# A change to a kernel

A Trainium2 kernel in raw Bass. Each change is traced through the code before it is run; then its result is given, and at the end why.

## The inputs

From the reference program:

~~~python
D_MODEL = 2048
BATCH = 1
SEQ = 256
DEPTH = 1
N_MIXERS = 4
MEM_LEN = 256
RMS_EPS = 1e-6
NEG = -1e30
BIG = 1e30
SSD_EXPAND = 2
SSD_D_INNER = SSD_EXPAND * D_MODEL
SSD_HEAD_DIM = 64
SSD_N_HEADS = SSD_D_INNER // SSD_HEAD_DIM
SSD_N_GROUPS = 8
SSD_HPG = SSD_N_HEADS // SSD_N_GROUPS
SSD_D_STATE = 128
SSD_CONV = 4
SSD_CHUNK = 128
SSD_CONV_DIM = SSD_D_INNER + 2 * SSD_N_GROUPS * SSD_D_STATE
SSD_IN_DIM = SSD_D_INNER + SSD_CONV_DIM + SSD_N_HEADS
NSA_HEAD_DIM = 128
NSA_N_HEADS = D_MODEL // NSA_HEAD_DIM
NSA_KV_GROUPS = 4
NSA_HPG = NSA_N_HEADS // NSA_KV_GROUPS
NSA_KV_DIM = NSA_KV_GROUPS * NSA_HEAD_DIM
NSA_CMP_BLOCK = 32
NSA_CMP_STRIDE = 16
NSA_CMP_HIDDEN = 256
NSA_SLC_BLOCK = 64
NSA_TOPK = 16
NSA_N_LOCAL = 2
NSA_WINDOW = 512
NSA_Q_BLOCK = 64
NSA_WIN_Q_BLOCK = 128
NSA_IN_DIM = NSA_N_HEADS * NSA_HEAD_DIM + 6 * NSA_KV_DIM + 3 * NSA_N_HEADS
SGU_CHUNK = 128
SGU_WIDTH = 2 * D_MODEL
SGU_GROUPS = 8
SGU_GROUP_DIM = SGU_WIDTH // SGU_GROUPS
XA_HEADS = 4
def setup_inputs(seed=0):
    out = dict(first_inputs(seed))
    for name, value in second_inputs(seed + 1).items():
        if name != "x":
            out[name + "_2"] = value
    return out
def setup_inputs(seed=0):
    import zlib
    import numpy as np
    out = dict(_drawn_inputs(seed))
    spreads = {}
    factors = {'ffn_conv_b': 3.42,
     'kv_norm_g_2': 8.0,
     'fgate_b_2': 64.0,
     'norm1_g_2': 5.354,
     'norm2_g_2': 8.0,
     'conv_b_2': 8.0,
     'final_g_2': 7.958}
    for name, (base, spread) in spreads.items():
        noise = np.random.default_rng([zlib.crc32(name.encode()), seed]).standard_normal(out[name].shape)
        drawn = base * np.exp(spread * noise) if base else spread * noise
        out[name] = __import__('jax').numpy.asarray(drawn.astype(out[name].dtype))
    for name, factor in factors.items():
        out[name] = (out[name] * factor).astype(out[name].dtype)
    return out
~~~

## The kernel

This version passes the check below. Parts that the changes do not touch are left out, as marked.

~~~python
from contextlib import ExitStack
import numpy as np
import concourse.bass as bass
from concourse import mybir
F32 = mybir.dt.float32
F32R = mybir.dt.float32r
ALU = mybir.AluOpType
ACT = mybir.ActivationFunctionType
AX_X = mybir.AxisListType.X
P = 128
L = 256
TT = L // P
# ... lines 13 to 15 left out
NB = D // BLK
# ... lines 17 to 23 left out
CONV_CH = (DI + 2 * GROUPS * NST) // P
SSD_TAPS = 4
# ... lines 26 to 28 left out
FC = F // P
FB = F // BLK
FFN_TAPS = 3
# ... lines 32 to 118 left out
    use, n = {}, [0] * 4
    for name, i, b in order:
        use[name, i] = (b, n[b])
# ... lines 122 to 150 left out
def program(nc, I, out):
    with ExitStack() as ctx:
# ... lines 153 to 157 left out
        hT_hi, hT_lo = hT[:, :, 0, :], hT[:, :, 1, :]
# ... lines 159 to 257 left out
        PB = [ctx.enter_context(nc.psum_tensor(f"PB{k}", [P, BLK], F32)) for k in range(4)]
# ... lines 259 to 284 left out
        h_hi_done = sem("h_hi_done")
# ... lines 286 to 326 left out
        def col(name, k):
            return cols[:, bass.ds(k + COLS[name][0], 1)]
# ... lines 329 to 332 left out
        def keys(tt, causal=True):
# ... lines 334 to 358 left out
        def split_count(n, tt, b):
            if n in BY_GROUP:
                return 8 * t_idx(n) + 2 * b + tt + 1
            at = FIRST_TILE_ORDER.index(b) if tt == 0 and n in BY_TILE else b
            return 8 * t_idx(n) + 4 * tt + at + 1
# ... lines 364 to 487 left out
        def _(pool):
# ... lines 489 to 506 left out
            def branch_root(post, scale=None):
# ... lines 508 to 511 left out
                if scale is not None:
                    sc = scale[:, 1:2]
# ... lines 514 to 518 left out
                if scale is not None:
# ... lines 520 to 594 left out
                    n = keys(tt)
                    if i < AH:
                        base, own_part = score[:, tt, 0:n], skew[:, i, (1 + tt) * P - n:(1 + tt) * P][:, ::-1]
                    else:
                        base, own_part = mask[:, tt, 0:n], cum_rows[:, i - AH, 0:n]
                    ins = nc.gpsimd.tensor_tensor(head_bias[i % 2][:, ragged[tt]], base, own_part, ALU.add)
                ins.then_inc(bias_ready, 1)
            pool.wait_ge(skew_landed, 16)
            pool.wait_ge(score_ready, 1)
            in2_full(pool, "values", 3)
            for i in range(AH):
                biases(i)
            pool.wait_ge(bias_ready, AH)
            pool.wait_ge(cum_stored, 16)
            pool.dma_start(cum_rows, bass.AP(cum_d.tensor, 0, [[0, P], [L, BH], [1, L]])).then_inc(cum_landed, 16)
            pool.wait_ge(cum_landed, 16)
            for i in range(AH, MIX):
                biases(i)
            in2_full(pool, "pv", MIX - 1)
            pool.dma_start(xn_big, x_d.rearrange("p (a n) -> p a n", a=TT)).then_inc(x_back, 16)
            inverse_root(N_2)
            pool.wait_ge(ffn_mul, 2 * FB)
            load_gain(I["final_g_2"])
            inverse_root(N_FIN, (0,))
            pool.wait_ge(gain_landed, 64)
            for nb in (0, 1):
                pool.wait_ge(x_new, x_count(5, 1, nb))
                gain_bank(nc.gpsimd, nb).then_inc(gained_early, 1)
            inverse_root(N_FIN, (1,))
        @block.scalar
        def _(act):
            def hi(q, land, j, n=4 * BLK, land_sem=None, first=False):
                act.wait_ge(land_sem or raw_landed[j], land)
                if not first:
                    act.wait_ge(quad_used, q - 3 + j)
                dst, src = (w_hi[:, j, :], raw[:, j, :]) if n == 4 * BLK else (quad(w_hi, j, n), quad(raw, j, n))
                nc.scalar.activation(dst, src, ACT.Copy).then_inc(hi_ready, 1)
            def hi_unit(unit, n=4 * BLK, js=range(4), first=False):
                for j in js:
                    hi(4 * unit, landed(unit), j, n, None, first)
            def hi_bc(g, j):
                act.wait_ge(c_landed[j], g * 16 + 16)
                hi(g * 12 + 4 * U_SSD, g * 48 + landed(U_SSD), j, 2 * NST)
            def evac(q, pair, dst, norm, n=BLK, func=ACT.Copy, c0=0):
                act.wait_ge(rstd_done, nth(norm, TT - 1))
                act.wait_ge(quad_used, q + 4)
                for tt in range(TT):
                    ins = nc.scalar.activation(dst[:, tt, 0:n], PB[2 * pair + tt][:, c0:c0 + n], func, scale=rstd(norm)[:, tt:tt + 1])
                ins.then_inc(proj_evac, 1)
            def square(n, tt, src, scratch):
                nc.scalar.activation(scratch, src, ACT.Square, accum_out=ssq(n)[:, tt:tt + 1]).then_inc(sq_done, 1)
            def h_hi(n, tt, gain, k0, quads=None, banks=range(4)):
                for b in banks:
                    if quads is not None:
                        act.wait_ge(quad_used, quads + b)
                    bank, full, _, uses = h_bank(n, tt, b)
# ... lines 651 to 659 stand in the diff
                for j in js:
                    ready(j)
                    nc.scalar.activation(hT_hi[:, j, :], src[:, j, :], ACT.Copy).then_inc(xs_hi, 1)
            def down_rest(name):
                unit, _, n, src = DOWN[name]
                with nc.scalar.Fori(0, n - 1) as i:
                    for j in range(4):
                        hi(i * 4 + 4 * (unit + 1), i * 16 + landed(unit + 1), j)
                        nc.scalar.activation(hT_hi[:, j, :], chunk(src, i * 4 + (4 + j)), ACT.Copy).then_inc(xs_hi, 1)
            def square_bank(n, tt, nb, src, scratch, each=None):
                k = tt * NB + nb
                ins = nc.scalar.activation(scratch[:, tt, nb * BLK:(nb + 1) * BLK], src, ACT.Square, accum_out=ssq_parts[:, k:k + 1])
                if nb == NB - 1:
                    ins.then_inc(sq_done, 1)
                elif each is not None:
                    ins.then_inc(each, 1)
            def square_sums(post, k, unit, tt, banks=range(NB)):
                for nb in banks:
                    acc_landed(act, k, unit, tt, nb)
                    square_bank(post, tt, nb, acc[tt][nb][:, :], xn_big, bank_squared)
            def square_residual(n, k, tt, scratch):
                for nb in range(NB):
                    act.wait_ge(x_new, x_count(k, tt, nb))
                    square_bank(n, tt, nb, xt[:, tt, nb * BLK:(nb + 1) * BLK], scratch)
            def after_down(unit, post, n, k, gain, k0, scratch=xn_big):
                if post is not None:
                    square_sums(post, k, unit, 0)
                hi_unit(unit, js=(0, 1))
                h_hi(n, 0, gain, k0, None, FIRST_TILE_ORDER[0:1])
                hi_unit(unit, js=(2,))
                if post is not None:
                    square_sums(post, k, unit, 1, (0,))
                act.wait_ge(quad_used, 4 * unit - 1)
                h_hi(n, 0, gain, k0, None, FIRST_TILE_ORDER[1:2])
                if post is not None:
                    square_sums(post, k, unit, 1, (1, 2, 3))
                act.wait_ge(quad_used, 4 * unit)
                h_hi(n, 0, gain, k0, None, FIRST_TILE_ORDER[2:3])
                hi_unit(unit, js=(3,))
                h_hi(n, 0, gain, k0, None, FIRST_TILE_ORDER[3:4])
                square_residual(n, k, 0, scratch)
                h_hi(n, 1, gain, k0, None, (0, 1))
                square_residual(n, k, 1, scratch)
                h_hi(n, 1, gain, k0, None, (2, 3))
            def hi_bcd(j):
                act.wait_ge(c_landed[j], 16)
                act.wait_ge(dt_landed[j], 16)
                hi(4 * U_SSD, landed(U_SSD), j, BCD, None, True)
            load_rows(act, True)
            act.wait_ge(pool_own, 2)
            nc.scalar.activation(mx[:, 0:1], ones[:, 0:1], ACT.Copy)
            for j in range(4):
                hi_bcd(j)
                if j == 0:
                    act.wait_ge(cols_ready, 1)
                for tt in range(TT):
# ... lines 716 to 726 left out
            def decays(g):
                act.wait_ge(diff_ready, g + 1)
                nc.scalar.activation(x[:, 0:2048], x[:, 0:2048], ACT.Exp).then_inc(decay_ready, 1)
            def states_out(uses):
                act.wait_ge(tf[0], uses)
                nc.scalar.activation(states, T[0][:, :], ACT.Copy).then_inc(te[0], 1)
            def y_out(g, after):
                for b in range(2):
                    act.wait_ge(tf[2 + b], after * 2 + tb[2 + b])
                    for c in range(2):
                        k = g * 4 + (2 * b + c)
                        ins = nc.scalar.activation(chunk(bigc, k), T2[2 + b][:, c, :], ACT.Copy, scale=col("ssd_norm_g", k))
                    ins.then_inc(te[2 + b], 1)
            def half_low(q, pair, dst):
                act.wait_ge(quad_used, q)
                for f in range(2):
                    ins = nc.scalar.activation(dst[:, f, :], PB[2 * pair + f][:, L:2 * L], ACT.Copy)
                ins.then_inc(ssd_low, 1)
            def group(g, prev, nxt):
                q = g * 12 + 4 * U_SSD
                land = lambda k: g * 48 + landed(U_SSD + k)
                def hi_next(j):
                    if nxt:
                        hi_bc(g + 1, j)
                    else:
                        hi(4 * U_WOUT, landed(U_WOUT), j)
                if prev:
                    for j in range(4):
                        hi(q + 4, land(1), j)
                    half_low(q + 4, 0, u_bc)
                    states_out(t0_states(g - 1) + 1)
                else:
                    hi(q + 4, land(1), 0)
                    for tt in range(TT):
                        square(N_X, tt, xt[:, tt, :], xn_big[:, tt, :])
                    hi(q + 4, land(1), 1)
                    time_steps_out()
                    hi(q + 4, land(1), 2)
                    time_steps_exp()
                    hi(q + 4, land(1), 3)
                    hi(q + 8, land(2), 0)
                    half_low(q + 6, 1, u_xs[:, 0:2, :])
                    act.wait_ge(cols_ready, 2)
                    act.wait_ge(exp_asked, 2)
                    nc.scalar.activation(dte, dte, ACT.Exp).then_inc(exp_done, 1)
                    nc.scalar.activation(eacs, acs[:, 1, :], ACT.Exp).then_inc(exp_done, 1)
                if prev:
                    hi(q + 8, land(2), 0)
                    half_low(q + 6, 1, u_xs[:, 0:2, :])
                hi(q + 8, land(2), 1)
                if prev:
                    act.wait_ge(bc_scaled, g)
                    act.wait_ge(tf[1], t1_from(g - 1) + 1)
                else:
                    act.wait_ge(tf[0], tb[0] + 1)
                for k in range(2):
                    c = g + (32 + 8 * k)
                    ins = nc.scalar.activation(bc[:, k, :], u_bc[:, k, :] if prev else T2[0][:, k, :], ACT.Identity, bias=col("ssd_conv_b", c),
                                               scale=col("ssd_conv_w", c + (SSD_TAPS - 1) * CONV_CH))
                ins.then_inc(bc_tap, 1)
                hi(q + 8, land(2), 2)
                if prev:
                    act.wait_ge(bc_tapped, g)
                else:
                    act.wait_ge(te[0], tb[0] + 1)
                nc.scalar.activation(big[:, 10240:10752], big[:, 10240:10752], ACT.Silu).then_inc(bc_ready, 1)
                if prev:
                    y_out(g - 1, g)
                hi(q + 8, land(2), 3)
                half_low(q + 8, 0, u_xs[:, 2:4, :])
                hi_next(0)
                act.wait_ge(xs_scaled, g + 1)
                for k in range(4):
                    c = g * 4 + k
                    ins = nc.scalar.activation(xc[:, k, :], u_xs[:, k, :], ACT.Identity, bias=col("ssd_conv_b", c),
                                               scale=col("ssd_conv_w", c + (SSD_TAPS - 1) * CONV_CH))
                ins.then_inc(xs_tap, 1)
                if nxt:
                    decays(g)
                    hi_next(1)
                else:
# ... lines 808 to 820 stand in the diff
            group(GROUPS - 1, True, False)
            states_out(t0_states(GROUPS - 1) + 1)
            y_out(GROUPS - 1, GROUPS)
            act.wait_ge(te[3], tb[3] + 2 * GROUPS)
            down_rest("wout")
            after_down(U_XQ, N_P1, N_H1, 1, "norm_pre", KC)
            def hi_mem(b):
                for tt in range(TT):
                    h_hi(N_MEM, tt, "norm_mem", 0, 4 * U_XQ + 1, (b,))
            def square_mem():
                for tt in range(TT):
                    for k, half_ in enumerate(mem_cols[tt]):
                        at = TT * tt + k
                        act.wait_ge(mem_landed[tt], 32)
                        ins = nc.scalar.activation(xn_big[:, tt, k * 1024:(k + 1) * 1024], half_, ACT.Square, accum_out=ssq_parts[:, at:at + 1])
                    ins.then_inc(sq_done, 1)
            for j in range(3):
                hi_unit(U_K, js=(j,))
                hi_mem(j)
            hi_unit(U_K, js=(3,))
            evac(4 * U_XQ, 0, u2[:, 0], N_H1, XW)
            hi_mem(3)
            hi_unit(U_V, js=(0,))
            square_mem()
            hi_unit(U_V, js=(1, 2))
            evac(4 * U_K, 1, u2[:, 1], N_MEM, XW)
            hi_unit(U_V, js=(3,))
            def exps(k, p, src, then, causal=True):
                par = k % 2
                for tt in range(TT):
                    n = keys(tt, causal)
                    ins = nc.scalar.activation(p[par][:, tt, 0:n], src(tt)[:, 0:n], ACT.Exp,
                                               bias=mx[:, 2 * par + tt:2 * par + tt + 1],
                                               accum_out=den[:, 2 * par + tt:2 * par + tt + 1])
                ins.then_inc(then, 1)
            def xa_exps(h):
                act.wait_ge(s_max, h + 1)
                if h >= 2:
                    xa_full(act, h - 2, 2)
                exps(h, prob, lambda tt: T2[2 + h % 2][:, tt, :], te[2 + h % 2], False)
            def prob_out(h):
                b = h % 2
                xa_full(act, b, 2 + h // 2)
                nc.scalar.activation(probT[h], T[b][:, :], ACT.Copy).then_inc(te[b], 1)
            hi_unit(U_XO, js=(0,))
            for h in (0, 1):
                xa_exps(h)
            hi_unit(U_XO, js=(1,))
            for h in (0, 1):
                prob_out(h)
            for h in (2, 3):
                xa_exps(h)
            hi_unit(U_XO, js=(2,))
            evac(4 * U_V, 0, xa_v, N_MEM, XW)
            for h in (2, 3):
                prob_out(h)
# ... lines 877 to 881 left out
            def ffn(n, norm, down_name):
# ... lines 883 to 885 left out
                def conv(i, dst, src, c0, tap):
                    for k in range(4):
                        c = i * 4 + k
                        ins = nc.scalar.activation(dst(c, k), src(k), ACT.Identity, bias=col(cb, c + c0),
                                                   scale=col(cw, c + (c0 + (FFN_TAPS - 1) * 2 * FC)))
                    ins.then_inc(tap, 1)
                def low_out(q, banks, dst):
                    act.wait_ge(quad_used, q + 4)
                    for f in range(4):
                        ins = nc.scalar.activation(dst[:, f, :], banks[f][:, L:2 * L], ACT.Copy)
# ... lines 896 to 913 left out
                def pair(i, first=False, last=False):
# ... lines 915 to 920 left out
                    if first:
                        evac(q, 0, u2[:, 0], norm)
# ... lines 923 to 955 left out
            def unit_low(k, a):
# ... lines 957 to 961 left out
                for f in range(2):
                    ins = nc.scalar.activation(staged(k)[:, 2 * a + f, :], PB[2 * a + f][:, L:2 * L], ACT.Copy)
# ... lines 964 to 970 left out
            def in2_copy(name, i, dst, src, func=ACT.Copy, scale=1.0):
                in2_full(act, name, i)
                nc.scalar.activation(dst, src, func, scale=scale).then_inc(te[in2_bank(name, i)], 1)
# ... lines 974 to 1001 left out
                        hi(4 * U_ODD, 48, j, ODD, odd_landed[j])
                    else:
                        hi_unit(U_IN2 + k + 1, js=(j,))
                    if k in HALVES:
                        if j % 2:
                            unit_low(k, j // 2)
                    elif j == 3:
                        unit_evac(k)
                        if U_IN2 + k == U_ODD:
                            odd_in()
                    attention(4 * k + j)
                    if 4 * k + j == S_FIRST:
                        down_first("wo2", lambda h: in2_taken(act, "pv", h))
            for h in range(MIX - LATE, MIX):
                in2_taken(act, "pv", h)
            down_rest("wo2")
            after_down(U_UP2, None, N_2, 4, "norm2_g_2", 0, tmp_big)
            ffn(2, N_2, "dn2")
            for tt in range(TT):
                square_residual(N_FIN, 5, tt, xn_big)
            act.wait_ge(gained_early, 2)
            act.wait_ge(rstd_done, nth(N_FIN, 1))
            s = slice(0, 2 * BLK)
            nc.scalar.activation(tmp_big[:, 1, s], tmp_big[:, 1, s], ACT.Copy, scale=rstd(N_FIN)[:, 1:2]).then_inc(scaled_out, 1)
            act.wait_ge(scaled_out, 1)
            act.dma_start(out[0, P:2 * P, s], tmp_big[:, 1, s]).then_inc(out_stored, 16)
        @block.tensor
        def _(pe):
            def bank_free(b, uses):
                if not isinstance(uses, int) or uses:
                    pe.wait_ge(te[b], uses)
            def up(q, pair, n, evac_before, after=None, norm=None, inside={}, entry=False):
                def products(j, tt, first=0, last=3, between={}):
                    wh, wl = quad(w_hi, j, n), quad(w_lo, j, n)
                    for c in range(4):
                        k = 4 * j + c
                        for t in tt:
                            o = PB[2 * pair + t][:, 0:n]
                            h, l = (a[:, k, t * P:(t + 1) * P] for a in (hT_hi, hT_lo))
                            nc.tensor.matmul(o, h, wh[:, c, :], start=(j == first and c == 0), stop=False)
                            nc.tensor.matmul(o, h, wl[:, c, :], start=False, stop=False)
                            ins = nc.tensor.matmul(o, l, wh[:, c, :], start=False, stop=(j == last and c == 3))
                            if (c, t) in between:
                                between[c, t]()
                        if c in between:
                            between[c]()
                    return ins
                by_tile = norm is not None and norm[0] in BY_TILE
                def split(tt, j):
                    _, _, empty, uses = h_bank(norm[0], tt, j)
                    pe.wait_ge(empty, uses + 1)
                by_quad = norm is not None and norm[0] in BY_GROUP
                if evac_before is not None:
                    pe.wait_ge(proj_evac, evac_before)
                if by_tile:
                    for j in FIRST_TILE_ORDER:
                        split(0, j)
                        pe.wait_ge(lo_ready, q + j + 1)
                        products(j, (0,), FIRST_TILE_ORDER[0], FIRST_TILE_ORDER[3],
                                 {1 + b: lambda b=b: norm_transposes(norm[0], norm[1], 1, (b,)) for b in range(2)}
                                 if j == FIRST_TILE_ORDER[3] else {})
                for j in range(4):
                    if by_quad:
                        split(0, j)
                    if entry and j == 0:
                        pe.wait_ge(lo_ready, q + 1)
                        products(0, (0,), between={1: inside[0]})
                        split(1, 0)
                        products(0, (1,)).then_inc(quad_used, 1)
                        continue
                    if norm is not None:
                        split(1, j)
                    if not by_tile:
                        pe.wait_ge(lo_ready, q + j + 1)
                    ins = products(j, (1,) if by_tile else (0, 1), between=inside.get(j, {}))
                    ins.then_inc(quad_used, 1)
                    if by_tile and j == 0:
                        norm_transposes(norm[0], norm[1], 1, (2, 3))
                    if after and j in after:
                        after[j]()
            def down(name, plan, then=None):
                unit, xi, n, _ = DOWN[name]
                def tile(j, tt, first, last, banks=range(NB)):
                    h, l = (t[:, j, tt * P:(tt + 1) * P] for t in (hT_hi, hT_lo))
                    for a, w in ((h, w_hi), (h, w_lo), (l, w_hi)):
                        for nb in banks:
                            ins = nc.tensor.matmul(acc[tt][nb][:, :], a, w[:, j, nb * BLK:(nb + 1) * BLK],
                                                   start=(first and j == 0 and a is h and w is w_hi),
                                                   stop=(last and j == 3 and a is l))
                    return ins
                def operands(q, xq, j):
                    pe.wait_ge(xs_lo, xq + j + 1)
                    pe.wait_ge(lo_ready, q + j + 1)
                def first_unit_in_parts(q, xq):
                    for part, (tt, banks, free, hooks) in enumerate(plan):
                        free()
                        for j in range(4):
                            if part == 0:
                                operands(q, xq, j)
                            ins = tile(j, tt, True, False, banks)
                            if part == len(plan) - 1:
                                ins.then_inc(quad_used, 1)
                            if j in hooks:
                                hooks[j]()
                def first_unit(q, xq, last):
                    for tt in range(TT):
                        for part, (banks, free, hooks) in enumerate(plan[tt]):
                            free()
                            for j in range(LAST_QUADS[tt] if last else 4):
                                if tt == 0 and part == 0:
                                    operands(q, xq, j)
                                ins = tile(j, tt, True, last, banks)
                                if tt == 1 and part == len(plan[tt]) - 1:
                                    ins.then_inc(quad_used, 1)
                                if j in hooks:
                                    hooks[j]()
                                if last and tt == 1:
                                    turn_first(j)
# ... lines 1120 to 1131 left out
                def turn_first(at):
                    if then is not None and at in FIRST_TILE_AT:
                        norm_transposes(then, xt, 0, (FIRST_TILE_AT[at],))
# ... lines 1135 to 1164 left out
            def norm_transposes(n, src, tt, banks=range(4)):
                for b in banks:
                    bank, full, empty, uses = h_bank(n, tt, b)
                    if uses:
                        pe.wait_ge(empty, uses)
                    pe.wait_ge(x_new, x_count(BY_TILE.index(n) + 1, tt, max(b, FIRST_TILE_BANK[b]) if tt == 0 else b))
                    for c in range(4):
                        k = 4 * b + c
                        ins = nc.tensor.transpose(bank[:, c * P:(c + 1) * P], src[:, tt, k * P:(k + 1) * P], ident[:, :])
                    ins.then_inc(full, 1)
            def turn_group(n, b):
                for tt in range(TT):
                    bank, full, empty, uses = h_bank(n, tt, b)
# ... lines 1178 to 1183 left out
                    for c in range(4):
                        k = 4 * b + c
                        part = xt[:, tt, k * P:(k + 1) * P] if n == N_X else mem_cols[tt][b // 2][:, k % 8 * P:(k % 8 + 1) * P]
                        ins = nc.tensor.transpose(bank[:, c * P:(c + 1) * P], part, ident[:, :])
# ... lines 1188 to 1237 left out
            def half_unit(q, js, views, pair, after):
                k = 0
                for j in js:
                    wh, wl = views(j)
                    pe.wait_ge(lo_ready, q + j + 1)
                    for c in range(KC // len(js)):
                        both = hT[:, k, :, :].rearrange("p a t -> p (a t)")
                        for f in range(2):
# ... lines 1246 to 1248 left out
                            ins = nc.tensor.matmul(o[:, 0:L], wl[:, c, s], hT_hi[:, k, :], start=False, stop=(k == KC - 1))
# ... lines 1250 to 1372 left out
            def up_turned(q, banks, free, after={}, uses=None):
                for j in range(4):
                    wh, wl = quad(w_hi, j, BLK), quad(w_lo, j, BLK)
                    pe.wait_ge(lo_ready, q + j + 1)
                    for c in range(4):
                        k = 4 * j + c
                        both = hT[:, k, :, :].rearrange("p a t -> p (a t)")
                        for f in range(4):
# ... lines 1381 to 1386 left out
                            ins = nc.tensor.matmul(banks[f][:, 0:L], wl[:, c, s], hT_hi[:, k, :], start=False, stop=(k == KC - 1))
# ... lines 1388 to 1390 left out
            def ffn(n, norm, down_name, done, then):
# ... lines 1392 to 1414 left out
                up(4 * unit, 0, BLK, None, None, (norm, xt))
# ... lines 1416 to 1427 left out
            def turn_unit(k):
                pe.wait_ge(proj_evac, E_IN2 + k)
                for b in range(2):
                    bank = PB[2 * (k % 2) + b]
                    for c in range(2):
                        for tt in range(TT):
                            ins = nc.tensor.transpose(bank[:, c * L + tt * P:c * L + (tt + 1) * P],
# ... lines 1435 to 1536 left out
                    for b in range(2):
                        head_values(2 * (f - S_VALUES[0]) + b)
                if f in S_QK:
                    scores(S_QK.index(f))
                if f - 1 in S_QK:
                    mix_turn(S_QK.index(f - 1))
                if f in S_PV:
                    mix_weighted(S_PV.index(f))
            for k, (kind, half_, _) in enumerate(IN2_UNITS):
                hooks = {j: lambda f=4 * k + j: attention(f) for j in range(4)}
                q = 4 * (U_IN2 + k)
                if k in HALVES:
                    for a in range(2):
                        if k > HALVES[0]:
                            pe.wait_ge(in2_joined[a], k - HALVES[0])
                        elif a == 0:
                            pe.wait_ge(turn_taken, 2)
                        else:
                            pe.wait_ge(proj_evac, E_ODD)
                        half_unit(q, (2 * a, 2 * a + 1), lambda j: (wide(w_hi, j), wide(w_lo, j)), a, hooks)
                    continue
                if kind == "bv":
                    pe.wait_ge(in2_joined[half_], len(HALVES))
                up(q, half_ if kind == "bv" else k, ODD if kind == "odd" else BLK, None, hooks, (N_1, xt) if k == 0 else None)
            def late(n):
                return lambda: mix_weighted(MIX - LATE + n)
            down("wo2", [(0, (0, 1), lambda: pe.wait_ge(proj_evac, E_BV), {2: late(0), 3: late(1)}),
                         (0, (2, 3), lambda: pe.wait_ge(proj_evac, E_BV + 1), {0: late(2), 1: late(3)}),
                         (1, range(NB), lambda: banks_free(N_2), {})], N_2)
            ffn(2, N_2, "dn2", "end", None)
        @block.vector
        def _(dve):
            own = Chain(dve, dve_own)
            V = nc.vector
            marks = iter(range(1, idle.shape[1]))
            def signal(semaphore):
                k = next(marks)
                V.memset(idle[:, k:k + 1], 0.0).then_inc(semaphore, 1)
            def lo(q, j, n=4 * BLK):
                dve.wait_ge(hi_ready, q + j + 1)
                dst, src, h = (w_lo[:, j, :], raw[:, j, :], w_hi[:, j, :]) if n == 4 * BLK else \
                    (quad(w_lo, j, n), quad(raw, j, n), quad(w_hi, j, n))
                V.tensor_tensor(dst, src, h.bitcast(F32), ALU.subtract).then_inc(lo_ready, 1)
            def lo_unit(unit, n=4 * BLK, js=range(4)):
                for j in js:
                    lo(4 * unit, j, n)
            def mean(n, tt, width):
                s = ssq(n)[:, tt:tt + 1]
                V.tensor_scalar(s, s, 1.0 / width, EPS, ALU.mult, ALU.add).then_inc(ms_done, 1)
            def means(n, width):
                for tt in range(TT):
                    dve.wait_ge(sq_done, sq_count(n, tt))
                    mean(n, tt, width)
            def bank_sums(n, tt):
                dve.wait_ge(sq_done, sq_count(n, tt))
                own(V.tensor_reduce(ssq(n)[:, tt:tt + 1], ssq_parts[:, tt * NB:(tt + 1) * NB], AX_X, ALU.add))
# ... lines 1593 to 1601 stand in the diff
                    ins.then_inc(empty, 1)
            def down_first(name, js=range(4)):
                _, xi, _, src = DOWN[name]
                for j in js:
                    dve.wait_ge(xs_hi, xi + j + 1)
                    V.tensor_tensor(hT_lo[:, j, :], src[:, j, :], hT_hi[:, j, :].bitcast(F32), ALU.subtract).then_inc(xs_lo, 1)
            def down_rest(name):
                unit, xi, n, src = DOWN[name]
                with V.Fori(0, n - 1) as i:
                    for j in range(4):
                        lo(i * 4 + 4 * (unit + 1), j)
                        dve.wait_ge(xs_hi, i * 4 + (xi + 4 + j + 1))
                        V.tensor_tensor(hT_lo[:, j, :], chunk(src, i * 4 + (4 + j)), hT_hi[:, j, :].bitcast(F32), ALU.subtract)\
                            .then_inc(xs_lo, 1)
            def branch_mean(post, tt, scale):
                s1 = ssq(post)[:, tt:tt + 1]
                bank_sums(post, tt)
                if scale is not None:
                    own(V.tensor_tensor(s1, s1, scale[:, tt:tt + 1], ALU.mult))
                    own(V.tensor_tensor(s1, s1, scale[:, tt:tt + 1], ALU.mult))
                mean(post, tt, D)
            def branch_scaled(post, tt, k, banks):
                dve.wait_ge(gain_landed, 16 * k)
                marks = []
                for nb in banks:
                    s = slice(nb * BLK, (nb + 1) * BLK)
                    if nb == NB - 1:
                        dve.wait_ge(sq_done, sq_count(post, tt))
                    else:
                        dve.wait_ge(bank_squared, ((k - 1) * TT + tt) * (NB - 1) + nb + 1)
                    marks.append(own.mark(V.tensor_tensor(tmp_big[:, tt, s], acc[tt][nb][:, :], u[:, s], ALU.mult)))
                return marks
            def branch_added(post, tt, scale, marks, third=None):
                r1 = rstd(post)[:, tt:tt + 1]
                dve.wait_ge(rstd_done, nth(post, tt))
                if scale is not None and tt == 0:
                    own(V.tensor_tensor(r1, r1, scale[:, tt:tt + 1], ALU.mult))
                for nb in range(NB):
                    s = slice(nb * BLK, (nb + 1) * BLK)
                    dve.wait_ge(dve_own, marks[nb])
                    V.scalar_tensor_tensor(xt[:, tt, s], tmp_big[:, tt, s], r1, xt[:, tt, s], ALU.mult, ALU.add).then_inc(x_new, 1)
                    if third is not None and nb == 2:
                        third()
            def product_added(tt, k, unit, src, third=None):
                for nb in range(NB):
                    s = slice(nb * BLK, (nb + 1) * BLK)
                    acc_landed(dve, k, unit, tt, nb)
                    V.tensor_tensor(xt[:, tt, s], acc[tt][nb][:, :], src[:, tt, s], ALU.add).then_inc(x_new, 1)
                    if third is not None and nb == 2:
                        third()
            def after_down(unit, k, post, scale, n, gain, k0):
                def scaled(tt, banks):
                    return [] if post is None else branch_scaled(post, tt, k, banks)
                def added(tt, marks, third=None):
                    if post is None:
                        product_added(tt, k, unit, xn_big, third)
                    else:
                        branch_added(post, tt, scale, marks, third)
                marks = scaled(0, range(NB))
                if post is not None:
                    branch_mean(post, 0, scale)
                added(0, marks)
                lo_unit(unit, js=(0, 1))
                h_lo(n, 0, gain, k0, FIRST_TILE_ORDER[0:1])
# ... lines 1666 to 1675 stand in the diff
                    bank_sums(n, tt)
                    mean(n, tt, D)
            def softplus(tmp, ask):
                terms = 7
                own(V.tensor_scalar(tmp[1], tmp[0], 0.0, None, ALU.max))
                V.scalar_tensor_tensor(tmp[2], tmp[0], -1.0, tmp[0], ALU.mult, ALU.min).then_inc(exp_asked, 1)
                dve.wait_ge(exp_done, ask)
                own(V.tensor_scalar(tmp[3], tmp[2], 2.0, None, ALU.add))
                own(V.reciprocal(tmp[4], tmp[3]))
                own(V.tensor_tensor(tmp[5], tmp[2], tmp[4], ALU.mult))
                own(V.tensor_tensor(tmp[6], tmp[5], tmp[5], ALU.mult))
                own(V.tensor_scalar(tmp[7], tmp[6], 1.0 / (2 * terms + 1), None, ALU.mult))
                for k in range(terms - 1, 0, -1):
                    own(V.scalar_tensor_tensor(tmp[7], tmp[7], 1.0 / (2 * k + 1), tmp[6], ALU.add, ALU.mult))
                own(V.scalar_tensor_tensor(tmp[7], tmp[7], 1.0, tmp[5], ALU.add, ALU.mult))
                own(V.scalar_tensor_tensor(tmp[0], tmp[7], 2.0, tmp[1], ALU.mult, ALU.add))
            def tap(dst, src, shift, w):
                return V.scalar_tensor_tensor(dst[:, shift:L], src[:, 0:L - shift], w, dst[:, shift:L], ALU.mult, ALU.add)
            dve.wait_ge(tf[2], 1)
            V.tensor_copy(cols[:, 0:FIRST_ROWS], T[2][:, 0:FIRST_ROWS]).then_inc(te[2], 1)
            dve.wait_ge(te[2], 1)
            signal(cols_ready)
            for j in range(4):
                lo_unit(U_SSD, BCD, (j,))
                for tt in range(TT):
                    h_lo(N_X, tt, "norm_pre", 0, (j,))
            def other_cols():
                dve.wait_ge(tf[2], TB["params"][2] + 1)
                V.tensor_copy(cols[:, FIRST_ROWS:P], T[2][:, FIRST_ROWS:P]).then_inc(te[2], 1)
                for b in range(2):
                    dve.wait_ge(tf[b], TB["params"][b] + 1)
                    c0 = P + b * BLK
                    n = min(BLK, NCOL - c0)
                    V.tensor_copy(cols[:, c0:c0 + n], T[b][:, 0:n]).then_inc(te[b], 1)
                dve.wait_ge(te[1], TB["params"][1] + 1)
                signal(cols_ready)
            def time_steps():
                dve.wait_ge(proj_evac, E_DT)
                dve.wait_ge(small_landed, 48)
                own(V.memset(yssq[:, 0, :], 0.0))
                dve.wait_ge(rstd_done, nth(N_X, TT - 1))
                for tt in range(TT):
                    V.tensor_scalar(ssd_diag[:, tt, :], ident[:, :], rstd(N_X)[:, tt:tt + 1], None, ALU.mult)
                t0 = sp_tmp[0].rearrange("p (a h) -> p a h", a=TT)
                own(V.tensor_tensor(t0, t0, dt_bias.unsqueeze(1).broadcast_to([P, TT, HEADS]), ALU.add))
                softplus(sp_tmp, 2)
                own(V.tensor_copy(vb[:, 0:128], sp_tmp[0]))
                V.scalar_tensor_tensor(da, dt, -1.0, a_log.unsqueeze(1).broadcast_to([P, TT, HEADS]), ALU.mult, ALU.mult)\
                    .then_inc(da_ready, 1)
            def sums():
                dve.wait_ge(tf[2], TB["dt"][2] + 1)
                own(V.tensor_copy(vb[:, 256:384], T[2][:, 0:128]))
                own(V.tensor_copy(rstd_row, T[2][:, L:2 * L]))
                own(V.tensor_tensor(dte, T[2][:, 128:192], acs[:, 0, :], ALU.subtract))
                signal(te[2])
                signal(exp_asked)
# ... lines 1732 to 1754 left out
            def bc_taps(g, prev):
                dve.wait_ge(bc_tap, g + 1)
                for t in range(SSD_TAPS - 2, -1, -1):
                    for k in range(2):
                        ins = tap(bc[:, k, :], u_bc[:, k, :] if prev else T2[0][:, k, :], SSD_TAPS - 1 - t,
                                  col("ssd_conv_w", g + (32 + 8 * k + t * CONV_CH)))
# ... lines 1761 to 1763 left out
            def xs_taps(g):
                dve.wait_ge(xs_tap, g + 1)
                for t in range(SSD_TAPS - 2, -1, -1):
                    for k in range(4):
                        ins = tap(xc[:, k, :], u_xs[:, k, :], SSD_TAPS - 1 - t, col("ssd_conv_w", g * 4 + (k + t * CONV_CH)))
# ... lines 1769 to 1813 left out
            def group(g, prev, nxt):
                q = g * 12 + 4 * U_SSD
                def lo_next(j):
                    if nxt:
# ... lines 1818 to 1848 left out
                if not nxt:
# ... lines 1850 to 1852 left out
                if nxt:
# ... lines 1854 to 1880 left out
            def xa_turned(use, dst, scale):
                for b in range(2):
                    xa_full(dve, b, use)
                    V.tensor_scalar(dst[:, 2 * b:2 * b + 2, :], T2[b], scale, None, ALU.mult).then_inc(te[b], 1)
# ... lines 1885 to 1929 left out
            def ffn(n, norm, down_name):
                unit, _, tb, cw, cb = FFN[n]
                m0, u0 = (n - 1) * FB, (n - 1) * (2 * FB - 1)
                def spread_rstd():
                    dve.wait_ge(rstd_done, nth(norm, TT - 1))
                    for tt in range(TT):
                        ins = V.tensor_scalar(rstd_diag[:, tt, :], ident[:, :], rstd(norm)[:, tt:tt + 1], None, ALU.mult)
# ... lines 1937 to 1941 left out
                def scaled(dst):
                    V.tensor_tensor(dst, dst, rstd_row.unsqueeze(1).broadcast_to([P, 4, L]), ALU.mult).then_inc(up_ready, 1)
                def gate_taps(i, first):
                    dve.wait_ge(gate_tap, i + (m0 + 1))
                    src = (lambda k: PB[2 + k // 2][:, (k % 2) * L:(k % 2 + 1) * L]) if first else (lambda k: gate_u[:, k, :])
                    for t in range(FFN_TAPS - 2, -1, -1):
                        for k in range(4):
                            ins = tap(chunk(bigc, i * 4 + k), src(k), FFN_TAPS - 1 - t, col(cw, i * 4 + (k + t * 2 * FC)))
# ... lines 1950 to 1952 left out
                def val_taps(i):
                    dve.wait_ge(val_tap, i + (m0 + 1))
                    for t in range(FFN_TAPS - 2, -1, -1):
                        for k in range(4):
                            ins = tap(vbc[:, k, :], val_u[:, k, :], FFN_TAPS - 1 - t, col(cw, i * 4 + (k + FC + t * 2 * FC)))
# ... lines 1958 to 1966 left out
                def pair(i, first=False, last=False):
# ... lines 1968 to 1972 left out
                    else:
                        joined(i * 2 + u0, PB, gate_u, lambda f: gate_bank_taken)
                        dve.wait_ge(gate_bank_taken, i * 4 + 4 * ((n - 1) * (FB - 1)))
                        scaled(gate_u)
# ... lines 1977 to 1988 left out
                    scaled(val_u)
# ... lines 1990 to 2210 left out
~~~

## The check

Each version is built for the chip and then run in the instruction-level simulator with its race detector on. The run must end, and the outputs must be finite and agree with the reference within bounds. A version can fail by a data race, a semaphore race, a deadlock, NaN or inf, wrong values, a read of memory that it has not written, or a refusal by the build. The simulator fills memory that was never written with NaN and refuses most reads of bytes that still belong to an earlier tile.

## Change 1, to the kernel above

~~~diff
--- before.py
+++ after.py
@@ -651,9 +651,8 @@
                     act.wait_ge(full, uses + 1)
                     for c in range(4):
                         k = 4 * b + c
-                        ins = nc.scalar.activation(hT_hi[:, k, tt * P:(tt + 1) * P], bank[:, c * P:(c + 1) * P], ACT.Copy,
-                                                   scale=col(gain, k0 + k))
-                    ins.then_inc(h_hi_done, 1)
+                        nc.scalar.activation(hT_hi[:, k, tt * P:(tt + 1) * P], bank[:, c * P:(c + 1) * P], ACT.Copy,
+                                             scale=col(gain, k0 + k)).then_inc(h_hi_done, 1)
             def down_first(name, ready, js=range(4)):
                 unit, _, _, src = DOWN[name]
                 act.wait_ge(quad_used, 4 * unit - 3)
@@ -808,13 +807,14 @@
                     down_first("wout", lambda j: act.wait_ge(te[3], tb[3] + 2))
                     hi_next(1)
                     hi_next(2)
-                    decays(g)
                 act.wait_ge(xs_tapped, g + 1)
                 nc.scalar.activation(big[:, 9216:10240], big[:, 9216:10240], ACT.Silu).then_inc(xc_ready, 1)
                 if nxt:
                     hi_next(2)
                 hi_next(3)
                 evac(q + 8, 1, zs, N_X, BLK, ACT.Silu)
+                if not nxt:
+                    decays(g)
             group(0, False, True)
             with nc.scalar.Fori(1, GROUPS - 1) as g:
                 group(g, True, True)
@@ -1593,9 +1593,9 @@
             def h_lo(n, tt, gain, k0, banks=range(4)):
                 for b in banks:
                     bank, _, empty, _ = h_bank(n, tt, b)
-                    dve.wait_ge(h_hi_done, split_count(n, tt, b))
                     for c in range(4):
                         k = 4 * b + c
+                        dve.wait_ge(h_hi_done, 4 * split_count(n, tt, b) + (c - 3))
                         s = slice(tt * P, (tt + 1) * P)
                         ins = V.scalar_tensor_tensor(hT_lo[:, k, s], bank[:, c * P:(c + 1) * P], col(gain, k0 + k),
                                                      hT_hi[:, k, s].bitcast(F32), ALU.mult, ALU.subtract)
@@ -1666,10 +1666,11 @@
                 marks = scaled(1, (0,))
                 lo_unit(unit, js=(2,))
                 h_lo(n, 0, gain, k0, FIRST_TILE_ORDER[1:2])
-                marks += scaled(1, (1, 2, 3))
+                marks += scaled(1, (1, 2))
                 h_lo(n, 0, gain, k0, FIRST_TILE_ORDER[2:3])
                 lo_unit(unit, js=(3,))
                 h_lo(n, 0, gain, k0, FIRST_TILE_ORDER[3:4])
+                marks += scaled(1, (3,))
                 added(1, marks, lambda: h_lo(n, 1, gain, k0, (0,)))
                 h_lo(n, 1, gain, k0, (1, 2, 3))
                 for tt in range(TT):
~~~

### Trace

1. The diff, hunk by hunk.
- `h_hi` (ACT): `then_inc(h_hi_done, 1)` moves from the last of four activations to each one. It touches `hT_hi`, the transpose bank and `h_hi_done`.
- `group` (ACT): for `not nxt`, `decays(g)` moves from before the `xs_tapped` wait to after `evac(q + 8, 1, zs, ...)`. It touches `x[:, 0:2048]`, `diff_ready`, `decay_ready`.
- `h_lo` (DVE): one wait per bank becomes one per chunk, at `4 * split_count + (c - 3)`. It reads the bank and `hT_hi`, and writes `hT_lo`.
- `after_down` (DVE): `scaled(1, (1, 2, 3))` becomes `(1, 2)`, with `(3,)` after the fourth `h_lo` call. It touches `acc[1][3]`, `tmp_big`, `dve_own`, `bank_squared`, `sq_done`.

2. Do the counts agree? A bank that is number s in the split order formerly raised `h_hi_done` to s; it now raises it from 4s-4 to 4s. For s=1 the waits are 1, 2, 3, 4. For norm index 0 by group with b=3, tt=1, s = 6+1+1 = 8 and the waits are 29 to 32. The next norm by tile, tt=0, at=0, has s=9 and waits 33 to 36. Each wait equals the position of the very activation that wrote chunk `k`, and only ACT's `h_hi` is printed as an incrementer. The counts close. Any other waiter on `h_hi_done` in left-out lines cannot be checked.

3. Does `h_lo` read `hT_hi[:, k, s]` after it is written? The semaphore is attached to the producing activation, and the Trainium skill's PSUM page says that such an update fires at completion. The SBUF dependency closes.

4. Who else is in the PSUM bank when `h_lo` starts? ACT reads `bank[:, c * P:(c + 1) * P]` and DVE reads the same expression. One chunk is 128 fp32 = 512 bytes, so four chunks fill one 2 KiB bank over all 128 partitions. In the old code DVE waited for s, which came only after chunk 3, so ACT had left the bank before DVE entered.
With the change, take s=1. ACT finishes chunk 0 and the count reaches 1. DVE passes its wait for 1 and reads columns 0:128 of the bank. ACT has nothing between chunk 0 and chunk 1, so it reads columns 128:256 of the same bank, in all four quadrants, at that time. DVE's chunk 1 waits for 2, which then lets it run beside ACT's chunk 2. Only chunk 3 (wait 4) has ACT out of the bank.

5. Is a read beside a read harmless when the columns differ? The Trainium skill's PSUM page says that ScalarE-read with VectorE-read on one bank and quadrant raises `PSUM_COLLISION`, disjoint columns included, and readers may get wrong data. The same kernel's `branch_scaled` makes DVE wait on `bank_squared` or `sq_done` before it reads `acc[tt][nb]`, which ACT only reads for the square; the ordering there is read after read too. No other printed wait lies between ACT's chunk c+1 and DVE's chunk c. The suspicion stands: an unordered bank conflict.

6. When is it first met? At the start DVE runs `lo_unit(U_SSD, BCD, (j,))` and then `h_lo(N_X, ...)`, so on some banks DVE may come late and miss ACT. In `after_down` the calls follow each other closely as well. The pair is unordered in every call regardless of timing.

7. Can the moved `decays` hang? `hi_next(3)` already waits `quad_used` at `q + 12`, the count that `evac(q + 8, ...)` also asks. So the delay adds the `xs_tapped` wait and the zs unit before `decay_ready`. Whether PE or DVE asks `decay_ready` ahead of those stands in left-out lines; no cycle shows in printed ones.

8. Does the late `scaled(1, (3,))` lose data or hang? Its `sq_done` wait is met by `square_sums(post, k, unit, 1, (1, 2, 3))`, which ACT issues before its third `h_hi`. No cycle arises with the DVE `h_lo` calls put ahead. `marks` is appended in order 0, 1, 2, 3, so `branch_added` waits on the right counts. Tile 1 `x_new` still follows. The reuse of `acc[1][3]` by PE depends on left-out `h_bank` and bank tables.

9. Weighing: the chunk-wise handover in `h_lo` is a bank conflict present on every bank of every norm. The moved `decays` is only a possible hang. The forecast is a race report on PSUM between the ACT and DVE reads.

Verdict before the run: it fails with a data race (chance of passing: 12 in 100).

### Result

The version failed with a data race.

~~~text
PsumBankConflict: PSUM bank conflict (core 0): DVE READ(T0) and the earlier Activation READ(T0) both use PSUM bank 4, partitions 0-31, and nothing orders them: the earlier instruction is Activation instruction #8 and engine DVE is only synchronized with Activation instructions through #5.
Prior Instruction I-958 : ACT Activation out=[dt.float32r@hT_set+1536:[[8192, 128], [1, 128]]] in=[dt.float32@T0_set+384:[[512, 128], [1, 128]], 0, dt.float32@cols_set+3:[[1072, 128], [1, 1]], 0] func=ActivationFunctionType.Copy  update:S[h_hi_done]++1
Current Instruction I-10104 : DVE TensorScalarPtr wait:S[h_hi_done]>=1 out=[dt.float32r@hT_set+256:[[8192, 128], [1, 128]]] in=[dt.float32@T0_set:[[512, 128], [1, 128]], dt.float32@cols_set:[[1072, 128], [1, 1]], dt.float32@hT_set:[[8192, 128], [1, 128]]] op0=AluOpType.mult reverse0=False op1=AluOpType.subtract reverse1=False apply_transpose=False is_tensor_scalar_addr=False is_scalar_tensor_tensor=True is_tensor_tensor_scan=False negate_second_output=False 
  F
~~~

## Trying a fix

Steps 4 and 5 found this. Current I-10104 is DVE's chunk 0 (`T0_set`, `h_hi_done>=1`); prior I-958 is ACT's chunk 3 (`T0_set+384`), instruction #8, while DVE knows ACT only through #5. DVE must wait for all four increments of a bank. The message is cut after its operands.

~~~diff
--- before.py
+++ after.py
@@ -1594,7 +1594,7 @@
                 for b in banks:
                     bank, _, empty, _ = h_bank(n, tt, b)
+                    dve.wait_ge(h_hi_done, 4 * split_count(n, tt, b))
                     for c in range(4):
                         k = 4 * b + c
-                        dve.wait_ge(h_hi_done, 4 * split_count(n, tt, b) + (c - 3))
                         s = slice(tt * P, (tt + 1) * P)
                         ins = V.scalar_tensor_tensor(hT_lo[:, k, s], bank[:, c * P:(c + 1) * P], col(gain, k0 + k),
~~~

Bank s leaves `h_hi_done` at 4s, so DVE enters only after ACT's last read of that bank; the first wait becomes 4. The per-chunk increments, the later `decays(g)` and the later `scaled(1, (3,))` stay. A left-out waiter on `h_hi_done` might still use the old count, and the moved `decays(g)` might close a cycle through left-out `decay_ready` waits. These hidden risks outweigh any doubt about the wait itself. Chance of passing: 71 in 100.

The patched version passed the check.

The run confirms the patch in the simulator; the patched version was not run on a chip. It cures the fault: DVE enters a bank after ACT's fourth read. It gives up the chunk-wise overlap in `h_lo`, and three of each four increments no longer release a wait there. The moved `decays(g)` and `scaled(1, (3,))` passed along. The forecast's left-out waiters were marked as doubts.

## Why change 1 failed

The rule comes from the message and the Trainium skill's PSUM page: two engines in one bank and quadrant must be ordered, reads against reads included, at whatever columns. Before the change, one increment after the last activation and one wait before the first `h_lo` read kept ACT and DVE apart.

A run on a chip would go wrong where the reads overlap: the skill page measured ScalarE and VectorE reads colliding with error 1004 and mostly wrong data. This kernel on a chip: not run.

The trace in hindsight. The forecast was right, and steps 4 and 5 decided it. The message shows chunk 0 against chunk 3; step 4 illustrated it with chunk 1, an equally unordered read. Step 7's "already waits `quad_used` at `q + 12`" needs the value of `U_WOUT`, which is left out. Step 6's "in every call" and step 9's "every bank of every norm" rest on left-out calls and on `h_bank`. The moved `decays(g)` of step 7 and the late `scaled(1, (3,))` of step 8 stand unchanged in the patched version, whose run ended and passed, so the doubts about a hang and about reuse of `acc[1][3]` close for the simulator. So does step 2's doubt about another waiter on `h_hi_done`, since the patched version keeps the increment after each activation.

To carry over. When two of TensorE, ScalarE and VectorE use one PSUM bank, check that any two accesses from different engines to the same quadrant of it are ordered one way or the other, even if both only read disjoint columns.
